# A change to a kernel

A Trainium2 kernel in Tile for eight cores. Each change is traced through the code before it is run; then its result is given, and at the end why.

## The inputs

From the reference program:

~~~python
D_MODEL = 2048
BATCH = 1
SEQ = 512
DEPTH = 1
HG_HEADS = 8
HG_DK = 128
HG_DV = 128
HG_WIDTH = HG_HEADS * HG_DK
HG_CHUNK = 64
AT_HEADS = 16
AT_KV_HEADS = 4
AT_HEAD_DIM = 64
AT_GROUP = AT_HEADS // AT_KV_HEADS
AT_WIDTH = AT_HEADS * AT_HEAD_DIM
KV_WIDTH = AT_KV_HEADS * AT_HEAD_DIM
WINDOW = 128
BLOCK = 128
N_BUCKETS = 32
MAX_EXACT = N_BUCKETS // 2
MAX_DISTANCE = 128
D_FF = 4 * D_MODEL
N_BRANCH = 2
EPS = 1e-6
NEG_INF = -1e30
IN_WIDTH = 4 * HG_WIDTH + AT_WIDTH + 2 * KV_WIDTH + N_BRANCH * D_MODEL
IN_OFFSETS = (
    HG_WIDTH,
    2 * HG_WIDTH,
    3 * HG_WIDTH,
    4 * HG_WIDTH,
    4 * HG_WIDTH + AT_WIDTH,
    4 * HG_WIDTH + AT_WIDTH + KV_WIDTH,
    4 * HG_WIDTH + AT_WIDTH + 2 * KV_WIDTH,
    4 * HG_WIDTH + AT_WIDTH + 2 * KV_WIDTH + D_MODEL,
)
kernel_name = "hgrn2_swa_sink_gated_hybrid_block"
_first_inputs = setup_float32
_narrow_inputs = setup_float32
~~~

The reference program's inputs, by name, type and shape, before any split over the cores:

~~~text
x: bfloat16 [1, 512, 2048]
c: bfloat16 [1, 2048]
w_ada: bfloat16 [1, 2048, 12288]
b_ada: bfloat16 [1, 12288]
norm1_g: bfloat16 [1, 2048]
norm2_g: bfloat16 [1, 2048]
w_in: bfloat16 [1, 2048, 9728]
hg_lb_logits: bfloat16 [2, 1024]
hg_out_norm_g: bfloat16 [1, 128]
q_norm_g: bfloat16 [1, 64]
k_norm_g: bfloat16 [1, 64]
attn_sinks: bfloat16 [1, 16]
rel_bias_table: bfloat16 [32, 16]
w_branch_hg: bfloat16 [1, 1024, 2048]
w_branch_attn: bfloat16 [1, 1024, 2048]
w_out: bfloat16 [1, 2048, 2048]
w_ff1: bfloat16 [1, 2048, 8192]
w_ff2: bfloat16 [1, 8192, 2048]
~~~

## The kernel

This version passes the check below. Parts that the changes do not touch are left out, as marked.

~~~python
import contextlib
import math
import numpy as np
import concourse.bass as bass
from concourse import mybir
A = mybir.AluOpType
F = mybir.ActivationFunctionType
X = mybir.AxisListType.X
bf = mybir.dt.bfloat16
f32 = mybir.dt.float32
u16 = mybir.dt.uint16
G = [list(range(8))]
NEG = -1e30
K = 1024
def input_shard_spec():
    return {}
def _bucket(n):
    if n < 16:
        return n
    v = np.float32(np.log(np.float32(n) / np.float32(16))) / np.float32(math.log(8.0))
    return min(16 + int(np.float32(v) * np.float32(16)), 31)
def _constants():
    onehot = np.zeros((33, 384), np.float32)
    onehot[32, :] = NEG
    for m in range(1, 129):
        onehot[_bucket(128 - m), m] = 1.0
        onehot[32, m] = 0.0
    s = np.arange(128)[:, None] % 64
    c = np.arange(64)[None, :]
    mask = (c >= s).astype(np.uint16)
    mask = np.repeat(mask[:, None, :], 4, axis=1).reshape(128, 256)
    return onehot, mask
def kernel(tc, ins, outs):
# ... lines 34 to 49 left out
    def gate(dma, other, why):
        tc.add_manual_dep(
            dma.ins,
            other.ins.name,
            mybir.DependencyInfo(mybir.DependencyClass.Sync, mybir.DependencyReason.DATA),
            reason=why,
        )
    es = contextlib.ExitStack()
    with es:
# ... lines 59 to 61 left out
        ps = es.enter_context(tc.psum_pool(name="ps", bufs=1))
        dr = es.enter_context(tc.tile_pool(name="dr", bufs=1, space=bass.MemoryType.DRAM))
        def mm_t(name):
            return ps.tile([128, 512], f32, name=name, tag="mm", bufs=2)
        def aux_t(name, shape=(128, 512), dt=f32):
            return ps.tile(list(shape), dt, name=name, tag="aux", bufs=2)
        def duo_t(name, shape, dt=f32):
            return ps.tile(list(shape), dt, name=name, tag="duo", bufs=2)
# ... lines 70 to 72 left out
        xs = big.tile([64, 2048], bf, name="xs", offset=136 * K)
        nc.sync.dma_start(out=xs[:], in_=x_d[bass.ds(pid * 64, 64), :])
        smp = cst.tile([16, 128], bf, name="smp")
        nc.scalar.dma_start(out=smp[:], in_=ins["c"][0].rearrange("(a p) -> a p", p=128))
        pid_v = nc.vector.partition_id()
        ident = cst.tile([128, 128], bf, name="ident")
        nc.scalar.dma_start(out=ident[:], in_=c_ident[:])
        tabf = cst.tile([33, 2], bf, name="tabf")
        nc.gpsimd.memset(tabf[:], 1.0)
        sinkb = cst.tile([128, 2], bf, name="sinkb")
        onehot = cst.tile([33, 384], bf, name="onehot")
        nc.scalar.dma_start(out=onehot[:], in_=c_onehot[:])
        ada1 = [big.tile([128, 2, 2, 1024], bf, name=f"ada1{h}", offset=(72 + 8 * h) * K) for h in range(2)]
        def load_ada1(h, j):
            return nc.sync.dma_start(
                out=ada1[h][:, :, j],
                in_=w_ada_d[:, bass.ds(pid * 2, 2), j * 2048 + h * 1024 : j * 2048 + h * 1024 + 1024],
            )
        for j in range(2):
            load_ada1(0, j)
        wp3 = big.tile([128, 16, 512], bf, name="wp3", offset=48 * K)
        def load_wp3(e, hh):
            ks = slice(hh * 8, hh * 8 + 8)
            return nc.sync.dma_start(
                out=wp3[:, ks, e * 256 : e * 256 + 256],
                in_=w_in_d[:, ks, bass.ds(c256 + 5632 + e * 2048, 256)],
            )
        load_wp3(0, 0)
        nc.sync.dma_start(out=tabf[0:32, :], in_=ins["rel_bias_table"][:, bass.ds(pid * 2, 2)])
        smb = cst.tile([48, 128], bf, name="smb")
        nc.sync.dma_start(out=smb[0:32, :], in_=b_ada_d[0:2].rearrange("j (a p) -> (j a) p", p=128))
        nc.sync.dma_start(out=smb[32:48, :], in_=ins["norm1_g"][0].rearrange("(a p) -> a p", p=128))
        smq = cst.tile([5, 128], bf, name="smq")
        nc.sync.dma_start(out=smq[0:2, :], in_=ins["hg_lb_logits"][:, bass.ds(c128, 128)])
        smo = cst.tile([14, 128], bf, name="smo")
        def load_gains():
            ds = [nc.scalar.dma_start(out=smq[2:3, :], in_=ins["hg_out_norm_g"][:, :])]
            for i, nm in enumerate(("q_norm_g", "k_norm_g")):
                d = nc.scalar.dma_start(
                    out=smq[3 + i : 4 + i, :].rearrange("a (o b) -> a o b", o=2),
                    in_=ins[nm][:, :].rearrange("a (o b) -> a o b", o=1).broadcast_to((1, 2, 64)),
                )
                ds.append(d)
            for d in ds:
                gate(d, sq_op, "norm first")
        def load_small():
            nc.sync.dma_start(
                out=smo[0:2, :], in_=ins["norm2_g"][0][bass.ds(c256, 256)].rearrange("(a p) -> a p", p=128)
            )
            for i in range(2):
                nc.sync.dma_start(
                    out=smo[2 + i * 6 : 8 + i * 6, :], in_=b_ada_d[:, bass.ds(c256 + i * 128, 128)]
                )
        maskt = cst.tile([128, 4, 64], u16, name="maskt")
        reset = big.tile([128, 8, 64], f32, name="reset", offset=88 * K)
        nc.gpsimd.memset(reset[:], 1.0)
        nc.gpsimd.memset(reset[:, :, 0:1], 0.0)
        mhalf = cst.tile([128, 12], f32, name="mhalf")
        nc.gpsimd.memset(mhalf[:], -0.5)
        zer = cst.tile([128, 32], bf, name="zer")
        nc.gpsimd.memset(zer[:], 0.0)
        q4 = big.tile([128, 4, 2, 128], bf, name="q4", offset=155 * K)
        nc.vector.memset(q4[:], 0.0)
        kk = big.tile([128, 4, 2, 128], bf, name="kk", offset=157 * K)
        nc.vector.memset(kk[:], 0.0)
        scT = big.tile([128, 4, 128], bf, name="scT", offset=159 * K)
        nc.vector.memset(scT[:], 0.0)
        hX = big.tile([128, 2, 8, 8, 64], bf, name="hX", offset=0)
        hT = big.tile([128, 16, 512], bf, name="hT", offset=16 * K)
        aG = [big.tile([128, 8, 16], f32, name=f"aG{h}", offset=152 * K + 512 * h) for h in range(2)]
        wp1 = big.tile([128, 16, 256], bf, name="wp1", offset=64 * K)
        kgroups = ((0, 4), (4, 8), (8, 12), (12, 16))
        def load_wp1(a, b, after):
            for co, base in ((128, 1024), (0, 0)):
                d = nc.sync.dma_start(out=wp1[:, a:b, co : co + 128], in_=w_in_d[:, a:b, bass.ds(c128 + base, 128)])
                gate(d, after, "weights after the gathers")
        with tc.collective(
            replica_groups=G, shared_outs=[hX[:], aG[0][:], aG[1][:]], sems=4, stream="a"
        ) as cc:
            ssq1 = cst.tile([64, 2], f32, name="ssq1")
            rst1 = cst.tile([64, 1], f32, name="rst1")
            sq = big.tile([64, 2048], bf, name="sq", offset=140 * K)
            csig = cst.tile([16, 128], f32, name="csig")
            cact = cst.tile([16, 128], bf, name="cact")
# ... lines 157 to 164 left out
            pcb = ps.tile([128, 64], bf, name="pcb", tag="mm", bufs=2)
            nc.tensor.transpose(pcb[:, 0:16], cact[:], ident[0:16, 0:16])
            cT = cst.tile([128, 18], bf, name="cT")
# ... lines 168 to 173 left out
            ms = tmp.tile([64, 1], f32, name="ms", tag="ms")
            nc.vector.tensor_scalar(ms[:], ssq1[:, 0:1], ssq1[:, 1:2], 1e-6, A.add, A.add)
            gate(nc.gpsimd.tensor_tensor(rst1[:], ms[:], mhalf[0:64, 0:1], A.pow), cact_op, "modulation first")
            xn = big.tile([64, 2048], bf, name="xn", offset=144 * K)
            xT = big.tile([128, 2, 8, 64], bf, name="xT", offset=148 * K)
# ... lines 179 to 191 left out
            def send_a(h, dst):
                aS = cst.tile([128, 16], f32, name=f"aS{h}")
                cp = nc.vector.tensor_copy(aS[:], dst[:, 0:16])
                n = cc.remote_dma_broadcast_einops(
                    aG[h][:], aS[:], remote_sem=cc.sems[2 + h], repeat="R p e -> S p R e"
                )
                cc.wait_inc(cc.sems[2 + h], n, acquire=[aG[h][:]])
                return cp
            def send_x(q):
                n = cc.remote_dma_broadcast_einops(
                    hX[:, q], xT[:, q], remote_sem=cc.sems[q], repeat="R p k f -> S p R k f"
                )
                trig = cc.last_trigger
                cc.wait_inc(cc.sems[q], n, acquire=[hX[:, q]])
                return trig
            def norm_x(q):
                xo_ = nc.vector.tensor_scalar(
                    xn[:, q * 1024 : q * 1024 + 1024], xs[:, q * 1024 : q * 1024 + 1024], rst1[:], None, A.mult
                )
                pt = aux_t("pt", (128, 8, 64), bf)
                for i in range(8):
                    o = (q * 8 + i) * 128
                    last = nc.tensor.transpose(pt[:, i], xn[:, o : o + 128], ident[0:64, 0:64])
                cp = nc.scalar.copy(xT[:, q], pt[:])
                return xo_, last, cp
            pada = mm_t("pada")
            last_g = gemv_rows(pada, 0, 0)[1]
            warm = aux_t("warm")
            def keep_warm(count, after):
                for i in range(count):
                    op = nc.tensor.matmul(
                        warm[:], ident[:], kk[:, 0:2].rearrange("p a b c -> p (a b c)"), start=True, stop=True
                    )
                    gate(op, after, "keeps the clock up until the gathers land")
            last_pt = norm_x(0)[1]
            gate(gemv_rows(pada, 0, 1)[0], last_pt, "token transposes first")
# ... lines 228 to 230 left out
            psm = ps.tile([128, 64], bf, name="psm", tag="mm", bufs=2)
            gate(nc.tensor.transpose(psm[:, 0:48], smb[:], ident[0:48, 0:48]), last_pt, "token transposes first")
            smT = cst.tile([128, 48], f32, name="smT")
            nc.vector.tensor_copy(smT[:], psm[:, 0:48])
            def b_col(j, i):
                n = 2 + i * 6 + j
                return smO[:, n : n + 1]
# ... lines 238 to 250 left out
            rbx = big.tile([128, 2, 6, 128], bf, name="rbx", offset=166 * K)
            nc.gpsimd.memset(rbx[:, :, 0], NEG)
            eds = []
            for hh in range(2):
                tb = tmp.tile([33, 128], bf, name="tb", tag="wk2", bufs=4)
# ... lines 256 to 260 left out
                et = tmp.tile([128, 384], bf, name="et", tag="wk", bufs=3)
                nc.scalar.copy(et[:], pe[:, 0:384])
                ed = dr.tile([128, 384], bf, name=f"ed{hh}")
                eds.append((ed, et))
            keep_warm(6, last_pe)
            for j in range(2):
                gate(load_ada1(1, j), cpA, "after the first gather")
            for a, b in kgroups[:2]:
                load_wp1(a, b, cpA)
            mod = cst.tile([128, 2, 2, 8], f32, name="mod")
            def modulation(h):
                red = tmp.tile([128, 16], f32, name="red", tag="red")
                nc.vector.tensor_reduce(red[:], aG[h][:].rearrange("p r e -> p e r"), X, A.add)
                bv = smT[:, 0:32].rearrange("p (j m) -> p j m", j=2)[:, :, h * 8 : h * 8 + 8]
                nc.vector.tensor_tensor(mod[:, h], red[:].rearrange("p (j m) -> p j m", j=2), bv, A.add)
                nc.vector.scalar_tensor_tensor(
                    mod[:, h, 1], mod[:, h, 1], 1.0, smT[:, 32 + h * 8 : 40 + h * 8], A.add, A.mult
                )
            def modulate(h):
                for k in range(8):
                    op = nc.vector.tensor_scalar(
                        hT[:, h * 8 + k].rearrange("p (r f) -> p r f", r=8),
                        hX[:, h, :, k],
                        mod[:, h, 1, k : k + 1],
                        mod[:, h, 0, k : k + 1],
                        A.mult,
                        A.add,
                    )
                return op
# ... lines 290 to 302 left out
            cpB = send_a(1, padb)
            gate(send_x(1), cpB, "first half and its weights go ahead")
            modulation(1)
            last_h = modulate(1)
        for a, b in ((8, 10), (10, 12), (12, 16)):
            load_wp1(a, b, cpB)
        wp2 = big.tile([128, 16, 448], bf, name="wp2", offset=32 * K)
        kvo = pid * 256 - (pid // 2) * 448 + 5120
        wada = {}
        def load_ada(nm, j, off):
            w = big.tile([128, 16, 256], bf, name="wada_" + nm, offset=off * K)
            d = nc.sync.dma_start(out=w[:], in_=w_ada_d[:, :, bass.ds(c256 + j * 2048, 256)])
            wada[nm] = w
            return d
        for a, b in ((0, 2), (2, 4)) + kgroups[1:]:
            if a == 8:
                mk = nc.sync.dma_start(out=maskt[:], in_=c_mask[:].rearrange("p (a b) -> p a b", a=4))
                gate(mk, cpB, "weights first")
                d = nc.sync.dma_start(
                    out=sinkb[:], in_=ins["attn_sinks"][0:1, bass.ds(pid * 2, 2)].broadcast_to((128, 2))
                )
                gate(d, cpB, "weights first")
                for ed, et in eds:
                    gate(nc.sync.dma_start(out=ed[:], in_=et[:]), cpB, "weights first")
            for co, wd, base in (
                (0, 128, c128 + 2048),
                (128, 128, c128 + 3072),
                (256, 128, c128 + 4096),
                (384, 64, kvo),
            ):
                nc.sync.dma_start(out=wp2[:, a:b, co : co + wd], in_=w_in_d[:, a:b, bass.ds(base, wd)])
        for hh in range(2):
            band = eds[hh][0][:].rearrange("p f -> (p f)")[0 : 128 * 383].rearrange("(p f) -> p f", f=383)
            nc.sync.dma_start(out=rbx[:, hh, 2:4].rearrange("p a b -> p (a b)"), in_=band[:, 0:256])
        load_wp3(0, 1)
        load_wp3(1, 0)
        wbr = big.tile([128, 2, 8, 256], bf, name="wbr", offset=88 * K)
        wout = big.tile([128, 16, 256], bf, name="wout", offset=96 * K)
        xo = cst.tile([128, 4, 256], bf, name="xo")
        def load_late(after):
            gate(load_ada("sc2", 4, 144), after, "weights after the gathers")
            load_small()
            nc.sync.dma_start(out=wbr[:, 0], in_=w_bh_d[:, :, bass.ds(c256, 256)])
            nc.sync.dma_start(out=wbr[:, 1], in_=w_ba_d[:, :, bass.ds(c256, 256)])
            nc.sync.dma_start(out=wout[:], in_=w_out_d[:, :, bass.ds(c256, 256)])
            nc.sync.dma_start(
                out=xo[:], in_=x_d.rearrange("(t p) d -> p t d", p=128)[:, :, bass.ds(c256, 256)]
            )
            load_ada("sh2", 3, 136)
        kvG = [big.tile([128, 8, 2, 64], bf, name=f"kvG{b}", offset=(136 + 2 * b) * K) for b in range(2)]
        kvS = cst.tile([128, 2, 2, 64], bf, name="kvS")
        kvsel = cst.tile([128, 2, 2, 2, 64], bf, name="kvsel")
        kv_slot = (pid_v // 2) * 2
        oS = cst.tile([128, 2, 2, 256], bf, name="oS")
        oG = [big.tile([128, 2, 8, 256], bf, name=f"oG{b}", offset=(72 + 8 * b) * K) for b in range(2)]
        th = cst.tile([128, 2, 2, 512], bf, name="th")
        cco = tc.collective(replica_groups=G, shared_outs=[o[:] for o in oG + kvG], sems=6, stream="o")
        with cco as cc:
            pf = aux_t("pf")
            pq = aux_t("pq")
            for k in range(16):
                op = nc.tensor.matmul(pf[:], wp1[:, k, 128:256], hT[:, k], start=(k == 0), stop=(k == 15))
                if k == 0:
                    gate(op, last_g0, "gate projections first")
                if k == 12:
                    psm2 = duo_t("psm2", (128, 16), bf)
                    gate(nc.tensor.transpose(psm2[:, 0:5], smq[:], ident[0:5, 0:5]), op, "projections first")
                    smU = cst.tile([128, 5], f32, name="smU")
                    gate(nc.vector.tensor_copy(smU[:], psm2[:, 0:5]), last_h, "modulation first")
                last_p1 = nc.tensor.matmul(pq[:], wp1[:, k, 0:128], hT[:, k], start=(k == 0), stop=(k == 15))
            lbd = cst.tile([128, 2], f32, name="lbd")
            lb = cst.tile([128, 2], f32, name="lb")
            nc.vector.tensor_tensor(lbd[:, 0:1], smU[:, 0:1], smU[:, 1:2], A.subtract)
            nc.scalar.activation(lb[:, 0:1], lbd[:, 0:1], F.Sigmoid)
            nc.scalar.activation(lb[:, 1:2], lbd[:, 0:1], F.Sigmoid, scale=-1.0)
            fl = lambda z: z[:].rearrange("p a b -> p (a b)")
            ft = big.tile([128, 512], f32, name="ft", offset=104 * K)
            nc.scalar.activation(ft[:], pf[:], F.Sigmoid)
            qs = big.tile([128, 512], f32, name="qs", offset=106 * K)
            nc.scalar.activation(qs[:], pq[:], F.Sigmoid)
            nc.vector.tensor_scalar(ft[:], ft[:], lb[:, 1:2], lb[:, 0:1], A.mult, A.add)
            lf = big.tile([128, 512], f32, name="lf", offset=108 * K)
            nc.scalar.activation(lf[:], ft[:], F.Ln)
            nc.vector.tensor_tensor(qs[:], qs[:], pq[:], A.mult)
            kt = big.tile([128, 512], f32, name="kt", offset=110 * K)
            nc.vector.tensor_scalar(kt[:], ft[:], -1.0, 1.0, A.mult, A.add)
            bt = big.tile([128, 8, 64], f32, name="bt", offset=112 * K)
            nc.vector.tensor_tensor_scan(fl(bt), fl(reset), lf[:], 0.0, A.mult, A.add)
            dt_ = big.tile([128, 8, 64], f32, name="dt_", offset=114 * K)
            nc.vector.tensor_tensor(dt_[:], bt[:], bt[:, :, 31:32].broadcast_to((128, 8, 64)), A.subtract)
            dl = big.tile([128, 8, 64], f32, name="dl", offset=116 * K)
            nc.vector.tensor_tensor(dl[:], bt[:, :, 63:64].broadcast_to((128, 8, 64)), bt[:], A.subtract)
            e1 = big.tile([128, 512], f32, name="e1", offset=118 * K)
            e2 = big.tile([128, 512], f32, name="e2", offset=120 * K)
# ... lines 397 to 400 left out
            q1 = big.tile([128, 512], bf, name="q1", offset=152 * K)
            k1 = big.tile([128, 512], bf, name="k1", offset=153 * K)
            k3 = big.tile([128, 512], bf, name="k3", offset=154 * K)
# ... lines 404 to 432 left out
            onesf = cst.tile([128, 128], f32, name="onesf")
            nc.gpsimd.memset(onesf[:], 1.0)
            cTf = cst.tile([128, 16], f32, name="cTf")
            gate(nc.scalar.copy(cTf[:], cT[:, 0:16]), cp_x, "token norms first")
            def dve_gemv(w, steps):
                acc = tmp.tile([128, 256], f32, name="acc", tag="acc", bufs=2)
                for k in range(16):
                    if k == 0:
                        op = nc.vector.tensor_scalar(acc[:], w[:, 0], cTf[:, 0:1], None, A.mult)
                    else:
                        op = nc.vector.scalar_tensor_tensor(
                            acc[:], w[:, k], cTf[:, k : k + 1], acc[:], A.mult, A.add
                        )
                    if k in steps:
                        steps[k](op)
                return acc
            p2 = [duo_t("p2", (128, 2, 512)) for _ in range(2)]
            def p2_mm(k, t):
                op = nc.tensor.matmul(
                    p2[t // 2][:, t % 2, 0:448],
                    hT[:, k, t * 128 : (t + 1) * 128],
                    wp2[:, k],
                    start=(k == 0),
                    stop=(k == 15),
                )
                if k == 0:
                    gate(op, last_p1, "first projections first")
                return op
            vh = big.tile([128, 4, 128], bf, name="vh", offset=160 * K)
            sg = big.tile([128, 4, 128], f32, name="sg", offset=161 * K)
            qk = big.tile([128, 4, 4, 64], bf, name="qk", offset=164 * K)
            ssqk = cst.tile([128, 4, 3], f32, name="ssqk")
            rqk = cst.tile([128, 4, 3], f32, name="rqk")
            sqk = big.tile([128, 4, 3, 64], f32, name="sqk", offset=118 * K)
            Sf = big.tile([128, 8, 128], f32, name="Sf", offset=130 * K)
            Sb = big.tile([128, 8, 128], bf, name="Sb", offset=134 * K)
            sinkf = cst.tile([128, 2], f32, name="sinkf")
            gate(nc.gpsimd.tensor_copy(sinkf[:], sinkb[:]), last_q4, "scores first")
            gqk = cst.tile([128, 1], f32, name="gqk")
            nc.vector.tensor_scalar(gqk[:], smU[:, 3:4], smU[:, 4:5], 0.125, A.mult, A.mult)
            ghalf = cst.tile([128, 1], f32, name="ghalf")
            nc.vector.tensor_scalar(ghalf[:], smU[:, 2:3], 0.5, None, A.mult)
            qT = big.tile([128, 2, 512], bf, name="qT", offset=169 * K)
            nmx = cst.tile([128, 2, 4], f32, name="nmx")
            mx = cst.tile([128, 2, 4], f32, name="mx")
            sums = cst.tile([128, 2, 4], f32, name="sums")
            esk = cst.tile([128, 2, 4], f32, name="esk")
            rden = cst.tile([128, 2, 4], f32, name="rden")
            pp = big.tile([128, 2, 2, 2, 256], bf, name="pp", offset=122 * K)
            pT = big.tile([128, 2, 2, 4, 128], bf, name="pT", offset=126 * K)
            sso = cst.tile([128, 4], f32, name="sso")
            ro = cst.tile([128, 4], f32, name="ro")
            on = big.tile([128, 4, 128], bf, name="on", offset=152 * K)
            ob = big.tile([128, 4, 2, 64], bf, name="ob", offset=153 * K)
            lgs, pOs, pts = {}, {}, {}
            last_on = {}
            def ch(eng, op):
                if eng in last_on:
                    tc.add_manual_dep(
                        op.ins,
                        last_on[eng].ins.name,
                        mybir.DependencyInfo(mybir.DependencyClass.NoSync, mybir.DependencyReason.DATA),
                        reason="order on this engine",
                    )
                last_on[eng] = op
                return op
            V, S, P, T = (lambda op: ch("v", op)), (lambda op: ch("s", op)), (lambda op: ch("p", op)), (lambda op: ch("t", op))
            rq = lambda b: rqk[:, 2 * b : 2 * b + 2].rearrange("p t (a b) -> p t a b", b=1)
            mh = lambda a: mhalf[:, 0 : 2 * a].rearrange("p (a b) -> p a b", a=2)
            def send(dst, src, sem, pat):
                n = cc.remote_dma_broadcast_einops(dst, src, remote_sem=cc.sems[sem], repeat=pat)
                P(cc.last_trigger)
                cc.wait_inc(cc.sems[sem], n, acquire=[dst])
            def kv_send(b):
                op = S(nc.scalar.copy(kvS[:, b], p2[b][:, :, 384:448]))
                send(kvG[b][:], kvS[:, b], 4 + b, "R p t d -> S p R t d")
                return op
            def from_psum(b):
                p, ts = p2[b], slice(2 * b, 2 * b + 2)
                S(nc.scalar.activation(sqk[:, ts, 0:2], p[:, :, 256:384].rearrange("p t (a b) -> p t a b", a=2), F.Square))
                S(nc.scalar.copy(vh[:, ts], p[:, :, 0:128]))
                tg = tmp.tile([128, 2, 128], f32, name="tg", tag="wk", bufs=3)
                S(nc.scalar.activation(tg[:], p[:, :, 128:256], F.Tanh, scale=0.5))
                return tg
            def ssq(b, lo, hi):
                ts = slice(2 * b, 2 * b + 2)
                V(nc.vector.tensor_reduce(ssqk[:, ts, lo:hi], sqk[:, ts, lo:hi], X, A.add))
                V(nc.vector.tensor_scalar(ssqk[:, ts, lo:hi], ssqk[:, ts, lo:hi], 1.0 / 64, 1e-6, A.mult, A.add))
            def rms(b, lo, hi):
                ts = slice(2 * b, 2 * b + 2)
                P(nc.gpsimd.tensor_tensor(rqk[:, ts, lo:hi], ssqk[:, ts, lo:hi], mh(hi - lo), A.pow))
            def q_scale(b):
                ts = slice(2 * b, 2 * b + 2)
                qp = p2[b][:, :, 256:384].rearrange("p t (a b) -> p t a b", a=2)
                V(nc.vector.tensor_tensor(qk[:, ts, 0:2], qp, rq(b)[:, :, 0:2].broadcast_to((128, 2, 2, 64)), A.mult))
            def gate_scale(b, tg):
                ts = slice(2 * b, 2 * b + 2)
                V(nc.vector.scalar_tensor_tensor(sg[:, ts], tg[:], 1.0, p2[b][:, :, 128:256], A.add, A.mult))
            def kv_pick(b):
                V(nc.vector.tensor_copy(kvsel[:, b], kvG[b][:, bass.ds(kv_slot, 2)]))
                kq = kvsel[:, b, 0].rearrange("p t (a b) -> p t a b", a=1)
                S(nc.scalar.activation(sqk[:, 2 * b : 2 * b + 2, 2:3], kq, F.Square))
            def k_scale(b):
                ts = slice(2 * b, 2 * b + 2)
                kq = kvsel[:, b, 0].rearrange("p t (a b) -> p t a b", a=1)
                V(
                    nc.vector.tensor_tensor(
                        qk[:, ts, 2:4],
                        kq.broadcast_to((128, 2, 2, 64)),
                        rq(b)[:, :, 2:3].broadcast_to((128, 2, 2, 64)),
                        A.mult,
                    )
                )
            pus, pqTs, ptps = {}, {}, {}
            def updates(b):
                pu = pus[b] = aux_t("pu", (128, 4, 128))
                for n in range(4 * b, min(4 * b + 4, 7)):
                    T(nc.tensor.matmul(pu[:, n % 4], kk[:, n // 2, n % 2], vh[:, n // 2], start=True, stop=True))
            def states(b):
                pu, ns = pus[b], range(4 * b, min(4 * b + 4, 7))
                for n in ns:
                    if n == 0:
                        V(nc.vector.tensor_copy(Sf[:, 0], pu[:, 0]))
                    else:
                        V(
                            nc.vector.scalar_tensor_tensor(
                                Sf[:, n], Sf[:, n - 1], bt[:, n, 63:64], pu[:, n % 4], A.mult, A.add
                            )
                        )
            def states_bf(b):
                m = slice(4 * b, min(4 * b + 4, 7))
                S(nc.scalar.copy(Sb[:, m], Sf[:, m]))
            def qk_T(b):
                pqT = pqTs[b] = aux_t("pqT", (128, 2, 256), bf)
                for i in range(2):
                    for t in range(2):
                        T(
                            nc.tensor.transpose(
                                pqT[:, i, t * 128 : (t + 1) * 128],
                                qk[:, 2 * b + t, 2 * i : 2 * i + 2].rearrange("p a b -> p (a b)"),
                                ident[:],
                            )
                        )
            def qk_evac(b):
                hf = slice(256 * b, 256 * b + 256)
                V(nc.vector.tensor_scalar(qT[:, 0, hf], pqTs[b][:, 0], gqk[:], None, A.mult))
                S(nc.scalar.copy(qT[:, 1, hf], pqTs[b][:, 1]))
            def logits(b):
                lg = lgs[b] = duo_t("lg", (128, 2, 2, 256))
                for h in range(2):
                    T(
                        nc.tensor.matmul(
                            lg[:, h].rearrange("p n s -> p (n s)"),
                            ident[:],
                            rbx[:, h, 2 * b : 2 * b + 4].rearrange("p a b -> p (a b)"),
                            start=True,
                            stop=False,
                        )
                    )
                for h in range(2):
                    hs = slice(h * 64, h * 64 + 64)
                    for i in range(2):
                        n = 2 * b + i
                        lo = 0 if n else 128
                        T(
                            nc.tensor.matmul(
                                lg[:, h, i, lo:256],
                                qT[hs, 0, n * 128 : (n + 1) * 128],
                                qT[hs, 1, n * 128 - 128 + lo : (n + 1) * 128],
                                start=False,
                                stop=(i == 1),
                            )
                        )
            def hg_mm(b):
                pO = pOs[b] = aux_t("pO", (128, 2, 128))
                for i in range(2):
                    t = 2 * b + i
                    T(nc.tensor.matmul(pO[:, i], scT[:, t], vh[:, t], start=True, stop=False))
                    for c in range(2):
                        n = 2 * t + c
                        if n == 0:
                            continue
                        T(nc.tensor.matmul(pO[:, i], q4[:, t, c], Sb[:, n - 1], start=False, stop=(c == 1)))
            def maxima(b):
                ns = slice(2 * b, 2 * b + 2)
                V(nc.vector.tensor_reduce(mx[:, :, ns], lgs[b][:], X, A.max))
                for h in range(2):
                    V(nc.vector.tensor_scalar(nmx[:, h, ns], mx[:, h, ns], sinkf[:, h : h + 1], -1.0, A.max, A.mult))
            def exps(b, h):
                for i in range(2):
                    n = 2 * b + i
                    lo = 0 if n else 128
                    S(
                        nc.scalar.activation(
                            pp[:, b, h, i, lo:256],
                            lgs[b][:, h, i, lo:256],
                            F.Exp,
                            bias=nmx[:, h, n : n + 1],
                            accum_out=sums[:, h, n : n + 1],
                        )
                    )
            def sink_exps(b):
                ns = slice(2 * b, 2 * b + 2)
                for h in range(2):
                    S(nc.scalar.activation(esk[:, h, ns], nmx[:, h, ns], F.Exp, bias=sinkf[:, h : h + 1]))
            osgs = {}
            def hg_square(b):
                so = tmp.tile([128, 2, 128], f32, name="so", tag="wk", bufs=3)
                S(nc.scalar.activation(so[:], pOs[b][:], F.Square))
                return so
            def hg_ssq(b, so):
                ts = slice(2 * b, 2 * b + 2)
                V(nc.vector.tensor_reduce(sso[:, ts], so[:], X, A.add))
                V(nc.vector.tensor_scalar(sso[:, ts], sso[:, ts], 1.0 / 128, 1e-6, A.mult, A.add))
                P(nc.gpsimd.tensor_tensor(ro[:, ts], sso[:, ts], mhalf[:, 0:2], A.pow))
            def hg_gate(b):
                osg = osgs[b] = tmp.tile([128, 2, 128], f32, name="osg", tag="wk", bufs=3)
                V(nc.vector.tensor_tensor(osg[:], pOs[b][:], sg[:, 2 * b : 2 * b + 2], A.mult))
            def hg_norm(b):
                ts = slice(2 * b, 2 * b + 2)
                V(
                    nc.vector.tensor_tensor(
                        on[:, ts],
                        osgs[b][:],
                        ro[:, ts].rearrange("p (a b) -> p a b", b=1).broadcast_to((128, 2, 128)),
                        A.mult,
                    )
                )
            def hg_T(b):
                pot = aux_t("pot", (128, 2, 128), bf)
                for i in range(2):
                    T(nc.tensor.transpose(pot[:, i], on[:, 2 * b + i], ident[:]))
                S(nc.scalar.activation(oS[:, b, 0], pot[:].rearrange("p a b -> p (a b)"), F.Copy, scale=ghalf[:]))
            def weights_T(b):
                ptp = ptps[b] = aux_t("ptp", (128, 2, 4, 128), bf)
                f = 0 if b else 1
                for h in range(2):
                    for i in range(2):
                        for x in range(f if i == 0 else 0, 2):
                            T(
                                nc.tensor.transpose(
                                    ptp[:, h, 2 * i + x], pp[:, b, h, i, x * 128 : (x + 1) * 128], ident[:]
                                )
                            )
            def weights_evac(b):
                f, ns = (0 if b else 1), slice(2 * b, 2 * b + 2)
                V(nc.vector.tensor_copy(pT[:, b, :, f:4], ptps[b][:, :, f:4]))
                V(nc.vector.tensor_tensor(rden[:, :, ns], sums[:, :, ns], esk[:, :, ns], A.add))
                V(nc.vector.reciprocal(rden[:, :, ns], rden[:, :, ns]))
            def attn_mm(b):
                ns = slice(2 * b, 2 * b + 2)
                po = aux_t("po", (128, 2, 2, 64))
                for h in range(2):
                    for i in range(2):
                        n = 2 * b + i
                        xs_ = range(0 if n else 1, 2)
                        for x in xs_:
                            T(
                                nc.tensor.matmul(
                                    po[:, i, h],
                                    pT[:, b, h, 2 * i + x],
                                    kvsel[:, (n - 1 + x) // 2, 1, (n - 1 + x) % 2],
                                    start=(x == xs_[0]),
                                    stop=(x == 1),
                                )
                            )
                V(
                    nc.vector.tensor_tensor(
                        ob[:, ns],
                        po[:],
                        rden[:, :, ns].rearrange("p h (n o) -> p n h o", o=1).broadcast_to((128, 2, 2, 64)),
                        A.mult,
                    )
                )
            def attn_T(b):
                poT = aux_t("poT", (128, 2, 128), bf)
                for i in range(2):
                    T(nc.tensor.transpose(poT[:, i], ob[:, 2 * b + i].rearrange("p a b -> p (a b)"), ident[:]))
                return S(nc.scalar.copy(oS[:, b, 1], poT[:].rearrange("p a b -> p (a b)")))
            def send_o(b, e):
                send(oG[b][:, e], oS[:, b, e], 2 * b + e, "R p f -> S p R f")
# ... lines 714 to 730 left out
            steps = gate_steps()
            def fill(n):
                for _ in range(n):
                    next(steps, None)
            for k in range(8):
                for t in range(4):
                    p2_mm(k, t)
            for k in range(8, 16):
                for t in range(2):
                    T(p2_mm(k, t))
            kv_op = kv_send(0)
            gate(load_wp3(1, 1), kv_op, "weights after the gathers")
            gate(load_ada("g1", 2, 0), kv_op, "weights after the gathers")
            tg0 = from_psum(0)
            ssq(0, 0, 2)
            rms(0, 0, 2)
            second = [(k, t) for k in range(8, 16) for t in (2, 3)]
            for k, t in second[:5]:
                T(p2_mm(k, t))
            updates(0)
            for k, t in second[5:]:
                T(p2_mm(k, t))
            states(0)
            kv_pick(0)
            states_bf(0)
            q_scale(0)
            gate_scale(0, tg0)
            ssq(0, 2, 3)
            load_late(kv_send(1))
            rms(0, 2, 3)
            tg1 = from_psum(1)
            ssq(1, 0, 2)
            rms(1, 0, 2)
            k_scale(0)
            fill(5)
            qk_T(0)
            updates(1)
            qk_evac(0)
            kv_pick(1)
            states(1)
            states_bf(1)
            fill(3)
            logits(0)
            hg_mm(0)
            ssq(1, 2, 3)
            rms(1, 2, 3)
            q_scale(1)
            so0 = hg_square(0)
            maxima(0)
            exps(0, 0)
            k_scale(1)
            hg_ssq(0, so0)
            fill(6)
            qk_T(1)
            qk_evac(1)
            exps(0, 1)
            hg_gate(0)
            gate_scale(1, tg1)
            fill(3)
            logits(1)
            weights_T(0)
            hg_mm(1)
            sink_exps(0)
            hg_norm(0)
            so1 = hg_square(1)
            maxima(1)
            hg_gate(1)
            hg_ssq(1, so1)
            weights_evac(0)
            fill(2)
            hg_T(0)
            exps(1, 0)
            exps(1, 1)
            fill(4)
            attn_mm(0)
            fill(2)
            attn_T(0)
            send_o(0, 0)
            send_o(0, 1)
            hg_norm(1)
            fill(1)
            hg_T(1)
            send_o(1, 0)
            sink_exps(1)
            fill(4)
            weights_T(1)
            weights_evac(1)
            fill(4)
            attn_mm(1)
            fill(3)
            last_o = attn_T(1)
            send_o(1, 1)
            fill(48)
        brow = cst.tile([1, 256], bf, name="brow")
        nc.sync.dma_start(out=brow[:], in_=b_ada_d[5:6, bass.ds(c256, 256)])
        ones1 = cst.tile([1, 128], bf, name="ones1")
        nc.gpsimd.memset(ones1[:], 1.0)
        onesb = cst.tile([128, 128], bf, name="onesb")
        nc.gpsimd.memset(onesb[:], 1.0)
        gb = cst.tile([128, 2, 256], f32, name="gb")
        ss2 = cst.tile([128, 2, 2], f32, name="ss2")
        def gate_bcast(acc, after):
            pgb = aux_t("pgb")
            hi = tmp.tile([128, 256], bf, name="hi", tag="wk2", bufs=4)
            lo = tmp.tile([128, 256], bf, name="lo", tag="wk2", bufs=4)
            nc.vector.tensor_copy(hi[:], acc[:])
            nc.vector.tensor_tensor(lo[:], acc[:], hi[:], A.subtract)
            op = nc.tensor.matmul(pgb[:, 0:256], ones1[:], brow[:], start=True, stop=False)
            gate(op, after, "after the projections")
            nc.tensor.matmul(pgb[:, 0:256], onesb[:], hi[:], start=False, stop=False)
            nc.tensor.matmul(pgb[:, 0:256], onesb[:], lo[:], start=False, stop=True)
            nc.vector.tensor_copy(gb[:, 1], pgb[:, 0:256])
        wf1 = [big.tile([128, 16, 256], bf, name=f"wf1{q}", offset=o * K) for q, o in enumerate((32, 40, 64, 104))]
        def load_wf1(piece, after):
            q, h = piece // 2, piece % 2
            ks = slice(h * 8, h * 8 + 8)
            d = nc.sync.dma_start(out=wf1[q][:, ks], in_=w_f1_d[:, ks, bass.ds(pid * 1024 + q * 256, 256)])
            gate(d, after, "weights between the gathers")
        for piece in range(3):
            load_wf1(piece, last_o)
        wf2 = [big.tile([128, 32, 256], bf, name=f"wf2{q}", offset=(48, 136)[q] * K) for q in range(2)]
        def load_wf2(piece, after):
            a = (piece % 4) * 8
            d = nc.sync.dma_start(
                out=wf2[piece // 4][:, a : a + 8], in_=w_f2_d[:, piece * 8 : piece * 8 + 8, bass.ds(c256, 256)]
            )
            gate(d, after, "weights between the gathers")
        mG = [big.tile([128, 8, 2, 128], bf, name=f"mG{c}", offset=(16 + 4 * c) * K) for c in range(4)]
        sG = [cst.tile([128, 8, 1], f32, name=f"sG{c}") for c in range(4)]
        h2G = [big.tile([128, 8, 2, 128], bf, name=f"h2G{c}", offset=4 * c * K) for c in range(4)]
        x1 = cst.tile([128, 4, 256], f32, name="x1")
        ss1 = cst.tile([128, 4], f32, name="ss1")
        rs2 = cst.tile([128, 4], f32, name="rs2")
        ccm = tc.collective(
            replica_groups=G, shared_outs=[m[:] for m in mG + sG + h2G], sems=12, stream="m"
        )
        with ccm as cc:
            um = big.tile([128, 2, 512], f32, name="um", offset=116 * K)
            def branch(dst, e, b, ts):
                for j in range(2):
                    for k in range(8):
                        op = nc.tensor.matmul(
                            dst[:, j],
                            wbr[:, e, k, j * 128 : j * 128 + 128],
                            oG[b][:, e, k, ts],
                            start=(k == 0),
                            stop=(k == 7),
                        )
                return op
            def merge(c, pb):
                ts = slice(c * 128, (c + 1) * 128)
                ua = tmp.tile([128, 2, 128], f32, name="ua", tag="ua", bufs=2)
                nc.vector.scalar_tensor_tensor(ua[:], th[:, 1, :, ts], 1.0, pb, A.add, A.mult)
                mS = tmp.tile([128, 2, 128], bf, name="mS", tag="wk2", bufs=4)
                op = nc.vector.tensor_tensor(mS[:], um[:, :, ts], ua[:], A.add)
                n = cc.remote_dma_broadcast_einops(
                    mG[c][:], mS[:], remote_sem=cc.sems[c], repeat="R p j t -> S p R j t"
                )
                cc.wait_inc(cc.sems[c], n, acquire=[mG[c][:]])
                for piece in ((), (3,), (), ())[c]:
                    load_wf1(piece, op)
            for b in range(2):
                ts = slice(b * 256, b * 256 + 256)
                pbh = aux_t("pbh", (128, 2, 256))
                branch(pbh, 0, b, slice(0, 256))
                nc.vector.scalar_tensor_tensor(um[:, :, ts], th[:, 0, :, ts], 1.0, pbh[:], A.add, A.mult)
                for i in range(2):
                    pb = mm_t("pb")[:, 0:256].rearrange("p (j t) -> p j t", j=2)
                    last_br = branch(pb, 1, b, slice(i * 128, i * 128 + 128))
                    merge(2 * b + i, pb)
                if b == 0:
                    psm3 = duo_t("psm3", (128, 16), bf)
                    nc.tensor.transpose(psm3[:, 0:14], smo[:], ident[0:14, 0:14])
                    smO = cst.tile([128, 14], f32, name="smO")
                    nc.vector.tensor_copy(smO[:], psm3[:, 0:14])
                    psc2 = duo_t("psc2", (128, 64))
                    gate(gemv(psc2[:, 0:2], wada["sc2"], 0)[0], last_br, "branches first")
                    for i in range(2):
                        nc.vector.tensor_scalar(ss2[:, i, 0:1], psc2[:, i : i + 1], b_col(4, i), 1.0, A.add, A.add)
                        nc.vector.tensor_scalar(ss2[:, i, 0:1], ss2[:, i, 0:1], smO[:, i : i + 1], None, A.mult)
                    pg1 = duo_t("pg1", (128, 64))
                    gemv(pg1[:, 0:2], wada["g1"], 0)
                    gc = cst.tile([128, 2], f32, name="gc")
                    dg = tmp.tile([128, 2, 128], f32, name="dg", tag="acc", bufs=2)
            for i in range(2):
                nc.vector.tensor_scalar(gc[:, i : i + 1], pg1[:, i : i + 1], b_col(2, i), 0.5, A.add, A.mult)
                nc.vector.tensor_scalar(dg[:, i], ident[:], gc[:, i : i + 1], None, A.mult)
            pgb1 = duo_t("pgb1", (128, 256))
            for i in range(2):
                op = nc.tensor.matmul(pgb1[:, i * 128 : i * 128 + 128], onesf[:], dg[:, i], start=True, stop=True)
                gate(op, last_br, "branches first")
# ... lines 922 to 937 left out
            def out_x1(c, pw, after_dve=None, after_add=None):
# ... lines 939 to 944 left out
                sx = tmp.tile([128, 256], f32, name="sx", tag="wk", bufs=3)
                op = nc.scalar.activation(sx[:], x1[:, c], F.Square, accum_out=ss1[:, c : c + 1])
                for piece in ((4,), (), (), ())[c]:
                    load_wf1(piece, op)
                n = cc.remote_dma_broadcast_einops(
                    sG[c][:], ss1[:, c : c + 1], remote_sem=cc.sems[4 + c], repeat="R p f -> S p R f"
                )
                cc.wait_inc(cc.sems[4 + c], n, acquire=[sG[c][:]])
            def norm2_a(c, after=None):
                sm = tmp.tile([128, 1], f32, name="sm", tag="sm")
                op = nc.vector.tensor_reduce(sm[:], sG[c][:].rearrange("p r f -> p (r f)"), X, A.add)
                if after is not None:
                    gate(op, after, "norm of an earlier chunk first")
                first = nc.vector.tensor_scalar(sm[:], sm[:], 1.0 / 2048, 1e-6, A.mult, A.add)
                nc.gpsimd.tensor_tensor(rs2[:, c : c + 1], sm[:], mhalf[:, 0:1], A.pow)
                x1n = tmp.tile([128, 256], bf, name="x1n", tag="wk2", bufs=4)
                xn_op = nc.vector.tensor_scalar(x1n[:], x1[:, c], rs2[:, c : c + 1], None, A.mult)
                return first, xn_op, x1n
            def norm2_b(c, x1n, after=None):
                pxt = aux_t("pxt", (128, 2, 128), bf)
                h2S = tmp.tile([128, 2, 128], bf, name="h2S", tag="wk2", bufs=4)
                for i in range(2):
                    op = last_tr = nc.tensor.transpose(pxt[:, i], x1n[:, i * 128 : (i + 1) * 128], ident[:])
                    if i == 0 and after is not None:
                        gate(op, after, "projections first")
                for i in range(2):
                    last = nc.vector.tensor_scalar(
# ... lines 972 to 982 left out
            psh = duo_t("psh", (128, 64))
            gate(gemv(psh[:, 0:2], wada["sh2"], 0)[0], pw1, "projections first")
            for i in range(2):
                op = nc.vector.tensor_scalar(ss2[:, i, 1:2], psh[:, i : i + 1], b_col(3, i), None, A.add)
# ... lines 987 to 998 left out
            n3 = norm2_b(3, a3[2])
        for piece in range(4):
            load_wf2(piece, (n2, n3)[piece // 2][1])
        ffS = big.tile([128, 4, 8, 128], bf, name="ffS", offset=128 * K)
        ffG = [big.tile([128, 8, 8, 128], bf, name=f"ffG{c}", offset=o * K) for c, o in enumerate((72, 88, 112, 16))]
        yG = [big.tile([128, 8, 256], bf, name=f"yG{c}", offset=(152 + 4 * c) * K) for c in range(4)]
        with tc.collective(
            replica_groups=G, shared_outs=[y[:] for y in ffG + yG], sems=13, stream="f"
        ) as cc:
            for c in range(4):
                for g in range(2):
                    pf1 = mm_t("pf1").rearrange("p (m t) -> p m t", m=4)
                    for i in range(4):
                        m = g * 4 + i
                        for k in range(16):
# ... lines 1014 to 1020 left out
                            if k == 0 and (c == 0 and m >= 4 or c == 1):
                                gate(op, (n2 if c == 0 and m < 7 else n3)[0], "norms of the last chunks first")
                    rl = tmp.tile([128, 4, 128], f32, name="rl", tag="wk", bufs=3)
                    nc.scalar.activation(rl[:], pf1[:], F.Relu)
                    ld = nc.vector.tensor_tensor(ffS[:, c, g * 4 : g * 4 + 4], rl[:], rl[:], A.mult)
                    if c == 0:
                        gate(ld, a3[1], "norms of the last chunks first")
                    n = cc.remote_dma_broadcast_einops(
                        ffG[c][:, :, g * 4 : g * 4 + 4],
# ... lines 1030 to 1038 left out
            wg2 = big.tile([128, 16, 256], bf, name="wg2", offset=0)
            d = nc.sync.dma_start(out=wg2[:], in_=w_ada_d[:, :, bass.ds(c256 + 5 * 2048, 256)])
            gate(d, ff_c1, "weights between the gathers")
            def ff2(c):
                pf2 = mm_t("pf2") if c < 2 else aux_t("pf2")
                for r in range(8):
                    for m in range(8):
                        k = r * 8 + m
                        op = nc.tensor.matmul(
                            pf2[:, 0:256], ffG[c][:, r, m], wf2[k // 32][:, k % 32], start=(k == 0), stop=(k == 63)
                        )
                return pf2, op
            def finish(c, pf2):
                yt = tmp.tile([128, 256], f32, name="yt", tag="wk", bufs=3)
                nc.vector.tensor_tensor(yt[:], pf2[:, 0:256], gb[:, 1], A.mult)
                yo = tmp.tile([128, 256], bf, name="yo", tag="wk2", bufs=4)
                nc.vector.tensor_tensor(yo[:], yt[:], x1[:, c], A.add)
                n = cc.remote_dma_broadcast_einops(
                    yG[c][:], yo[:], remote_sem=cc.sems[8 + c], repeat="R p f -> S p R f"
                )
                cc.wait_inc(cc.sems[8 + c], n, acquire=[yG[c][:]])
                nc.sync.dma_start(
                    out=out_d[c * 128 : (c + 1) * 128, :], in_=yG[c][:].rearrange("p r f -> p (r f)")
                )
# ... lines 1063 to 1068 left out
            for h in range(2):
# ... lines 1070 to 1079 left out
                yt = tmp.tile([128, 128], f32, name="yt3", tag="wk", bufs=3)
                nc.vector.tensor_tensor(yt[:], pf3[:, 0:128], gb[:, 1, hs], A.mult)
                yo = tmp.tile([128, 128], bf, name="yo3", tag="wk2", bufs=4)
# ... lines 1083 to 1090 left out
~~~

## The check

Each version is built for the chip and then run in the instruction-level simulator with its race detector on. The run must end, and the outputs must be finite and agree with the reference within bounds. A version can fail by a data race, a semaphore race, a deadlock, NaN or inf, wrong values, a read of memory that it has not written, or a refusal by the build. The simulator fills memory that was never written with NaN and refuses most reads of bytes that still belong to an earlier tile. Tile gives a tile its slot at its first write; tiles of one tag take their slots in the order in which the code first writes them, while other ready work may be reordered; a deadlock over slots is found when the kernel is built. The race detector takes semaphore waits and drains, with what follows from them, as order. Queue order serves between TensorE's matmuls and transposes, except in the row-tile case below; on another engine it does not order a compute instruction's write after an earlier compute instruction's read, whatever the distance. It also counts as data races, when nothing orders them, two engines on one PSUM bank and 32-partition quadrant, reads included; two matmuls from different row tiles of one tiling mode into one bank and quadrant; and two Pool instructions in which different Q7 cores both read or both write the same 16 partitions, the cores being counted from each operand's start partition. A wait on an engine's compute instruction covers its earlier compute instructions. Most reads of SBUF or PSUM bytes last written under another tensor's name are refused, padding included.

## Change 1, to the kernel above

~~~diff
--- before.py
+++ after.py
@@ -348,7 +348,6 @@
             nc.sync.dma_start(
                 out=xo[:], in_=x_d.rearrange("(t p) d -> p t d", p=128)[:, :, bass.ds(c256, 256)]
             )
-            load_ada("sh2", 3, 136)
         kvG = [big.tile([128, 8, 2, 64], bf, name=f"kvG{b}", offset=(136 + 2 * b) * K) for b in range(2)]
         kvS = cst.tile([128, 2, 2, 64], bf, name="kvS")
         kvsel = cst.tile([128, 2, 2, 2, 64], bf, name="kvsel")
@@ -762,60 +761,60 @@
             ssq(1, 0, 2)
             rms(1, 0, 2)
             k_scale(0)
-            fill(5)
+            fill(6)
             qk_T(0)
             updates(1)
             qk_evac(0)
+            gate_scale(1, tg1)
+            q_scale(1)
             kv_pick(1)
-            states(1)
-            states_bf(1)
             fill(3)
             logits(0)
             hg_mm(0)
             ssq(1, 2, 3)
             rms(1, 2, 3)
-            q_scale(1)
             so0 = hg_square(0)
             maxima(0)
-            exps(0, 0)
             k_scale(1)
             hg_ssq(0, so0)
-            fill(6)
+            exps(0, 0)
+            states(1)
+            states_bf(1)
+            fill(8)
             qk_T(1)
             qk_evac(1)
             exps(0, 1)
             hg_gate(0)
-            gate_scale(1, tg1)
-            fill(3)
+            hg_norm(0)
+            fill(2)
             logits(1)
+            sink_exps(0)
+            fill(1)
             weights_T(0)
             hg_mm(1)
-            sink_exps(0)
-            hg_norm(0)
             so1 = hg_square(1)
             maxima(1)
+            weights_evac(0)
             hg_gate(1)
             hg_ssq(1, so1)
-            weights_evac(0)
+            exps(1, 0)
+            fill(5)
+            hg_T(0)
+            exps(1, 1)
             fill(2)
-            hg_T(0)
-            exps(1, 0)
-            exps(1, 1)
-            fill(4)
             attn_mm(0)
-            fill(2)
+            fill(3)
             attn_T(0)
             send_o(0, 0)
             send_o(0, 1)
+            sink_exps(1)
+            weights_T(1)
             hg_norm(1)
-            fill(1)
+            weights_evac(1)
+            fill(2)
             hg_T(1)
             send_o(1, 0)
-            sink_exps(1)
-            fill(4)
-            weights_T(1)
-            weights_evac(1)
-            fill(4)
+            fill(1)
             attn_mm(1)
             fill(3)
             last_o = attn_T(1)
@@ -846,8 +845,9 @@
             ks = slice(h * 8, h * 8 + 8)
             d = nc.sync.dma_start(out=wf1[q][:, ks], in_=w_f1_d[:, ks, bass.ds(pid * 1024 + q * 256, 256)])
             gate(d, after, "weights between the gathers")
-        for piece in range(3):
+        for piece in range(2):
             load_wf1(piece, last_o)
+        gate(load_ada("sh2", 3, 136), last_o, "weights after the gathers")
         wf2 = [big.tile([128, 32, 256], bf, name=f"wf2{q}", offset=(48, 136)[q] * K) for q in range(2)]
         def load_wf2(piece, after):
             a = (piece % 4) * 8
@@ -887,7 +887,7 @@
                     mG[c][:], mS[:], remote_sem=cc.sems[c], repeat="R p j t -> S p R j t"
                 )
                 cc.wait_inc(cc.sems[c], n, acquire=[mG[c][:]])
-                for piece in ((), (3,), (), ())[c]:
+                for piece in ((), (2,), (), (3,))[c]:
                     load_wf1(piece, op)
             for b in range(2):
                 ts = slice(b * 256, b * 256 + 256)
~~~

### Trace

1. The diff, hunk by hunk.
   - `load_late` loses `load_ada("sh2", 3, 136)`: an 8 KiB tile (16*256*2 bytes) at 136K–144K.
   - The emission order in collective "o" changes: `gate_scale(1)` and `q_scale(1)` earlier, `states(1)` and `states_bf(1)` later, the `exps`, `hg_norm`, `sink_exps`, `weights_*` and `hg_T` calls moved, fill counts altered. Tags aux, duo and wk, and chains V, S, P, T.
   - `range(3)` becomes `range(2)`; sh2 is loaded after `last_o`.
   - `merge` loads piece 2 at c=1 and piece 3 at c=3: `wf1[1]`, 40K–48K.

2. Where does sh2 land? The `kvG` tiles hold 136K–138K and 138K–140K. Their reader is `kv_pick`, via `kvG[b][:, bass.ds(kv_slot, 2)]`, for b=0 and 1, both long before `last_o`. The remote writes into them are waited on by `cc.wait_inc(cc.sems[4 + b], ...)` before those reads. So the new DMA comes after both releases. `wf2[1]`, 136K–152K, follows and waits for sh2's release. The printed reader is `gemv(psh[:, 0:2], wada["sh2"], 0)`, emitted after the new load, so the dictionary key exists. `gemv` and `gate_steps` are partly left out; no printed line reads sh2 earlier.

3. Are the wf1 pieces complete? Pieces 0,1 fill `wf1[0]`; 2 fills `wf1[1][:, 0:8]`, 3 fills `[:, 8:16]`; 4 stays in `out_x1`. Each of 0–4 is loaded once. Piece 3 waits on the `mS` add of chunk 3. Could it stall the sync queue in a cycle? `wbr`, `xo`, `wout`, brow and sh2 are all issued ahead of it, and merge(3) needs nothing queued behind it. No cycle there.

4. Aux slots, bufs=2, in new order: pu0, pqT0, pu1, pO0, pqT1, ptp0, pO1, pot0, po0, poT0, ptp1, pot1, po1, poT1. For each it is enough that the readers of the one two before, and of those before that, stand ahead.
   - pu1 needs `states(0)`: emitted earlier.
   - pO0 needs `qk_evac(0)`: earlier.
   - pqT1 needs pu1, whose reader `states(1)` has moved. Does it still precede `qk_T(1)`? Yes, it stands just before `fill(8)`.
   - For ptp0 these are `hg_square(0)` and `hg_gate(0)`; for pO1 `qk_evac(1)`; for pot0 `weights_evac(0)`; for po0 `hg_square(1)` and `hg_gate(1)`; all precede.
   - For ptp1 it is the `ob` multiply of `attn_mm(0)`; for pot1 the S copy of `attn_T(0)`; for po1 `weights_evac(1)`; for poT1 the S activation of `hg_T(1)`. All precede.
   Every chain follows emission order, so no wait points forward.

5. Duo: p2[0], p2[1], lg0, lg1. lg1 takes p2[1]'s slot; its last readers `q_scale(1)` and `gate_scale(1)` now stand well before `logits(1)`. lg0 needs p2[0], read last by `gate_scale(0)`, also earlier. Tag wk, bufs=3: tg0, tg1, so0, osg0, so1, osg1. osg0 needs tg0, so1 needs tg1 (`gate_scale(1)`), osg1 needs so0 (`hg_ssq(0)`); each has finished in emission order.

6. Are values written before use?
   - `q_scale(1)` uses rqk columns 0:2 from `rms(1, 0, 2)`: before.
   - `k_scale(1)` needs `kv_pick(1)`, `ssq(1,2,3)` and `rms(1,2,3)`: before.
   - `hg_mm(0)` reads Sb 0–2 from `states_bf(0)`; `hg_mm(1)` reads Sb 3–6, where 4–6 come from the moved `states_bf(1)`, still ahead.
   - `hg_norm(0)` needs ro from `hg_ssq(0)` and osg0: ahead. It writes `on` at 152K over q1, whose consumers belong to the score stage (partly left out).
   - `weights_evac(1)` reads esk from `sink_exps(1)` and sums from `exps(1, *)`: ahead. `weights_evac(0)` likewise after `sink_exps(0)`.

7. PSUM engine pairs: `gate_scale(1)` on VectorE now follows `from_psum(1)` on ScalarE more closely, both reading p2[1]. The Trainium skill's PSUM page counts even two reads of one bank and quadrant as a collision; both go through one tile, where same-bank accesses from two engines are serialized.

8. Fill totals: 37+48 = 85 formerly, 36+48 = 84 now. `gate_steps` is left out; wp3 gives 512 columns, that is 4 output tiles of 16 k, 64 matmuls, so 84 leaves slack if a step is about one matmul. `next(steps, None)` tolerates exhaustion.

9. Weighing: no printed line yields a backward wait, an unwritten read or an unordered overlap. The riskiest access is sh2 over kvG at 136K, closed by both `kv_pick` reads and the gate on `last_o`. What remains uncertain is the unseen `gate_steps`. A pass is forecast.

Verdict before the run: it passes the check (chance of passing: 88 in 100).

### Result

The version passed the check.

## Why change 1 passed

A near version deadlocked:

~~~text
concourse.bass_interp.DeadlockException: Deadlock detected!
Tile pqT_727 (needed by I-728, InstMatmult from kernel.py::569) is waiting for a slot of tag 'aux' of pool 'ps' (bufs=2); all of that tag's slots are held by pO_697, pu_676.
If the tiles on a line above must be live at the same time, raise bufs= for their tag or give some of them another tag.
Core 0, ins I-729, InstMatmult from kernel.py::569 deadlocked waiting for instruction I-728, InstMatmult from kernel.py::569 to start in instruction I-729
Core 0, ins I-730, InstMatmult from kernel.py::569 deadlocked waiting for instruction I-728, InstMatmult from kernel.py::569 to start in instruction I-730
[cut]
~~~

From that version to this one:

~~~diff
--- before.py
+++ after.py
@@ -779,10 +779,10 @@
             hg_ssq(0, so0)
             exps(0, 0)
+            states(1)
+            states_bf(1)
             fill(8)
             qk_T(1)
             qk_evac(1)
             exps(0, 1)
-            states(1)
-            states_bf(1)
             hg_gate(0)
             hg_norm(0)
~~~

The place where the near version breaks is the pair of `aux` PSUM slots (`bufs=2`) at `qk_T(1)`. Before it, the code first writes `pu` in `updates(1)` and `pO` in `hg_mm(0)`, which hold both slots. The tile `pqT` of `qk_T(1)` therefore needs all readers of one of them to be finished.

The readers of `pu` are the VectorE operations in `states(1)`; the last reader of `pO` is `hg_gate(0)`. Every `V(...)` call is tied by `ch` to the previous `V(...)` operation in emission order. The change moves `states(1)` later but leaves it before `qk_T(1)`, behind `maxima(0)`, `k_scale(1)` and `hg_ssq(0, so0)`, none of which reads the new `pqT`. So `pu` is freed in time.

The near version emits `states(1)` after `qk_evac(1)`. That evacuation reads `pqT`, so on the chain `states(1)` waits for `qk_evac(1)`, which waits for `pqT`, which waits for `pu`. `hg_gate(0)` stands behind them as well, so `pO` cannot be freed either. The message states this: `pqT_727` waits for a slot of tag 'aux' held by `pO_697, pu_676`.

The deciding rule, that a slot is freed only after its tile's readers, combined with the order `ch` imposes, comes from the code and the message.

On a chip. No chip run of this version is shown, and a pass in the simulator leaves that open.

The trace in hindsight. The forecast was right. Step 4 decided it: it asked whether `states(1)` still precedes `qk_T(1)` and found it just before `fill(8)`, the exact placement whose loss deadlocks the near version. Step 2 words one thing loosely: `cc.wait_inc` only declares the count, and it is the reads in `kv_pick` that wait for it. Recounted: the fills are 37+48 = 85 and 36+48 = 84; the `aux` list of 14 tiles and the `wk` order hold; sh2 is 8 KiB over `kvG`'s 4 KiB. Step 8's slack rests on the left-out `gate_steps`, and step 6's order of `on` after q1's readers on partly left-out lines. The pass settles, for the simulator, the doubts about `gate_steps` and the moved sh2 load.

To carry over. When calls are reordered across chained engines, check at each new tile of a two-slot tag that every reader of one held tile is emitted ahead of every operation on its chain that needs the new tile.
